# A change to a kernel

A Trainium2 kernel in raw Bass. Each change is traced through the code before it is run; then its result is given, and at the end why.

## The inputs

From the reference program:

~~~python
D_MODEL = 1024
BATCH = 1
SEQ = 1024
DEPTH = 1
D_MIX = 2 * D_MODEL
D_POOL = D_MIX // 2
D_MLSTM = D_MIX - D_POOL
POOL_WINDOWS = (2, 4, 8, 16)
N_POOL_GROUPS = len(POOL_WINDOWS)
POOL_GROUP_DIM = D_POOL // N_POOL_GROUPS
N_HEADS = 4
HEAD_DIM = D_MLSTM // N_HEADS
QKV_BLOCK = 4
N_QKV_BLOCKS = D_MLSTM // QKV_BLOCK
CONV_WIDTH = 5
CHUNK = 128
N_DIRS = 2
EPS = 1e-6
NEG_INF = -1e30
D_MIX_2 = D_MODEL
HEAD_DIM_2 = 64
W_A = D_MIX_2 // 4
W_B = D_MIX_2 // 4
W_C = D_MIX_2 - W_A - W_B
N_HEADS_A = W_A // HEAD_DIM_2
N_Q_HEADS = W_C // HEAD_DIM_2
GQA_GROUP = 4
N_KV_HEADS = N_Q_HEADS // GQA_GROUP
KV_W = N_KV_HEADS * HEAD_DIM_2
CONV_WIDTH_2 = 31
CONV_PAD = CONV_WIDTH_2 // 2
WINDOW = 128
BLOCK = 128
N_BUCKETS = 32
MAX_DISTANCE = 128
LN_EPS = 1e-5
NEG_INF_2 = -1e30
DEEPNORM_ALPHA = (2 * DEPTH) ** 0.25
DEEPNORM_BETA = (8 * DEPTH) ** -0.25
SPLITS = (W_A, W_A, W_A,
          W_B, W_B, W_B,
          W_C, KV_W, KV_W, W_C)
_drawn_inputs = setup_inputs
def setup_inputs(seed=0):
    out = dict(first_inputs(seed))
    for name, value in second_inputs(seed + 1).items():
        if name != "x":
            out[name + "_2"] = value
    return out
def setup_inputs(seed=0):
    import zlib
    import numpy as np
    out = dict(_drawn_inputs(seed))
    spreads = {}
    factors = {'conv_b': 3.953,
     'ln_in_b_2': 2.77,
     'gmlp_ln_g_2': 8.0,
     'gmlp_ln_b_2': 53.043,
     'b_spatial_2': 6.273,
     'conv_b_2': 8.0,
     'conv_ln_g_2': 8.0,
     'conv_ln_b_2': 39.963,
     'attn_sink_2': 64.0,
     'rel_bias_2': 5.475,
     'post_ln_b_2': 2.737}
    for name, (base, spread) in spreads.items():
        noise = np.random.default_rng([zlib.crc32(name.encode()), seed]).standard_normal(out[name].shape)
        drawn = base * np.exp(spread * noise) if base else spread * noise
        out[name] = __import__('jax').numpy.asarray(drawn.astype(out[name].dtype))
    for name, factor in factors.items():
        out[name] = (out[name] * factor).astype(out[name].dtype)
    return out
~~~

## The kernel

This version passes the check below. Parts that the changes do not touch are left out, as marked.

~~~python
from contextlib import ExitStack
import numpy as np
import concourse.bass as bass
from concourse import mybir
F32 = mybir.dt.float32
F32R = mybir.dt.float32r
ALU = mybir.AluOpType
ACT = mybir.ActivationFunctionType
AX_X = mybir.AxisListType.X
P = 128
S = 1024
D = 1024
NT = S // P
KT = D // P
HALF = 512
CW = 256
# ... lines 17 to 82 left out
def build(nc, I, out):
# ... lines 84 to 89 left out
    W_POOL, W_OP, W_MX, W_MZ, W_OM, W_2 = 0, 8, 12, 16, 20, 24
    (W_BA, W_BB, W_AV, W_KV, W_Q0, W_AU, W_AG, W_CG0, W_BG, W_CG1, W_Q1) = range(W_2, W_2 + 11)
    W_O2 = W_2 + 11
# ... lines 93 to 105 left out
    def x2_count(w, i):
        if w - W_2 < 2:
            return X2_GROUPS.index((w - W_2, i)) + 1
        return first[w] - first[W_2] + i + 1
    TAIL = [(c, t) for c in range(2) for t in range(4)] + [(c, t) for t in range(4, NT) for c in range(2)]
    def done(w):
        if w - W_OM in (2, 3):
            return done_out(w - W_OM, NT - 1)
        if w == W_BA:
            return first[W_2] + x2_count(W_BA, 3)
        return first[w + 1]
# ... lines 117 to 130 left out
    with ctx:
# ... lines 132 to 142 left out
        wraw = sb("wraw", [P, KT, CW])
        whi = [sb(f"whi{i}", [P, KT, CW], F32R) for i in range(2)]
        wlo = [sb(f"wlo{i}", [P, KT, CW], F32R) for i in range(2)]
        SL = KT * S
        (u_hi, u_lo, qT0, qT1, kt0, kt1, v0, v1, ST0, ST1, Wb, yt1, tmpj, smzb, h2, Q, y2a, _q, y2b, glu, _h, agb) = region(
            2 * SL,
            [("u_hi", [P, KT, S], F32R), ("u_lo", [P, KT, S], F32R)],
            [("qT0", [P, 2, S], F32), ("qT1", [P, 2, S], F32),
             ("kt0", [P, NT, HD], F32), ("kt1", [P, NT, HD], F32),
             ("v0", [P, NT, AUG], F32), ("v1", [P, NT, AUG], F32),
# ... lines 153 to 210 left out
        def brd(q):
            return wraw[:, q % 4, :].rearrange("p (d t) -> p d t", d=2)
# ... lines 213 to 239 left out
        names = (
            "l_wraw l_cst l_mask l_hot l_rows l_g l_wn l_gb l_wg l_pw0 l_pw1 l_xh0 l_xh1 l_h0 l_h1 l_h2 l_h3 "
            "l_smz l_sml l_br0 l_br1 l_br2 l_br3 l_am l_ln l_rows2 l_rb0 l_rb1 l_kB l_po "
            "o_rel o_band o_h0 o_h1 o_mz0 o_mz1 o_sp0 o_sp1 o_out "
            "w_hi w_lo "
            "t_vec t_x t_gemm t_mix t_bt t_gate t_rows t_hw t_st t_upd t_inter "
            "t_intra t_h t_x2 t_sp t_cv t_vt t_sc t_pt t_pv "
            "v_chain v_vec v_xn v_ulo v_px v_yr v_ylo v_hp v_glu v_conv v_gs v_r v_rif v_cols v_hw v_C "
            "v_tot v_h v_hn v_y1 v_h2 v_lnv v_nmr v_xh v_x2lo v_bnv v_ln2 v_ug v_sp v_yab v_cv2 v_s v_rc "
            "v_o v_cg v_pT v_y2lo v_r2 v_gain v_out "
            "a_rel a_ss a_sd a_uhi a_px a_sz a_yhi a_um a_c a_mz a_bt a_r a_hq a_st a_W a_tmp a_t1 "
            "a_ymhi a_ss2 a_x2hi a_q a_av a_wsT a_glu a_k a_f a_cs "
            "a_p a_pT a_cg a_y2hi a_vt a_out "
            "g_init g_bd g_bdh g_br g_P g_kw g_ymul g_ymlo g_gob g_out g_part g_nm g_sk"
        ).split()
# ... lines 255 to 267 left out
        def feature_tile(w, i):
            return (i % 2, i // 2) if w in (W_POOL, W_BA, W_BB, W_Q1) else (i // 2, i % 2)
# ... lines 270 to 292 left out
        def _(sp_):
            def wt(w):
                name, c, layout = plan[w]
                if w >= 1:
                    sp_.wait_ge(s["w_lo"], w)
                if layout == "o":
                    k = c // 2 * HALF
                    sp_.dma_start(wraw[:, :, :].rearrange("p (k b) n -> p k (b n)", b=2), sources[name][k:k + HALF, :].rearrange("(k p) n -> p k n", p=P)
                                  [:, :, c % 2 * HALF:(c % 2 + 1) * HALF]).then_inc(s["l_wraw"], 16)
                    return
                sp_.dma_start(wraw[:, :, :], sources[name].rearrange("(k p) n -> p k n", p=P)
                              [:, :, c * CW:(c + 1) * CW]).then_inc(s["l_wraw"], 16)
# ... lines 305 to 308 left out
            wt(0)
# ... lines 310 to 335 left out
            wt(1)
            sp_.wait_ge(s["a_rel"], 1)
            sp_.dma_start(row_t.ap(), relst[:, :]).then_inc(s["o_rel"], 16)
            for g in range(4):
# ... lines 340 to 343 left out
                for w in (2 * g + 2, 2 * g + 3):
                    wt(w)
# ... lines 346 to 361 left out
            wt(W_OP + 2)
            for q in range(2):
# ... lines 364 to 366 left out
                wt(W_OP + 3 + q)
            wt(W_OP + 5)
# ... lines 369 to 375 left out
            for w in range(W_OP + 6, W_MZ + 2):
                wt(w)
            for n in range(16):
# ... lines 379 to 382 left out
                if n % 4 == 0:
                    wt(W_MZ + 2 + n // 4)
                if n == 9:
                    sp_.wait_ge(s["v_r"], 1)
                    for d in range(2):
                        for a in range(2):
                            sp_.dma_start(rms8[32 * d:32 * d + 4, a, :],
                                          rp[32 * d:32 * d + 32, a:a + 1]
                                          ).then_inc(s["l_am"], 16)
                if n == 11:
                    sp_.wait_ge(s["v_r"], 2)
                    for d in range(2):
                        sp_.dma_start(rpc[32 * d:32 * d + 32, 0:1],
                                      rms8[32 * d:32 * d + 4, 3, :]).then_inc(s["l_am"], 16)
                if n == 13:
                    sp_.wait_ge(s["v_r"], 3)
                    sp_.dma_start(nm_t.ap(), nM[:, :]).then_inc(s["o_rel"], 16)
            sp_.wait_ge(s["o_mz0"], 128)
            sp_.wait_ge(s["o_mz1"], 128)
            def gate_rows(n):
                dst = smzb[:, :] if n < 12 else smz_last(n - 12)
                j, nh = head_quarter(n)
                sp_.dma_start(dst, smz_d[:, j, nh * HALF:(nh + 1) * HALF]
                              ).then_inc(s["l_smz" if n < 12 else "l_sml"], 16)
            def load_h2(t):
                sp_.dma_start(h2[:, t:t + 2, :], hpool_d[:, t:t + 2, :]).then_inc(s[f"l_h{t // 2}"], 16)
            for n in range(12):
                if n == 0:
                    sp_.wait_ge(s["t_gate"], 1)
                    sp_.wait_ge(s["a_c"], KT)
                else:
                    sp_.wait_ge(s["g_ymul"], n)
                gate_rows(n)
                if n == 8:
                    sp_.wait_ge(s["t_intra"], 48)
                    sp_.wait_ge(s["g_kw"], 3 * 14)
                    load_h2(0)
                    load_h2(4)
                    for k in range(12, 16):
                        gate_rows(k)
            sp_.wait_ge(s["a_W"], NU)
            wt(W_OM + 2)
            sp_.wait_ge(s["t_intra"], NU)
            load_h2(2)
            sp_.wait_ge(s["g_kw"], 4 * 14)
            load_h2(6)
            sp_.dma_start(gob[:, :], I["norm_out_g"].partition_broadcast(P)).then_inc(s["l_ln"], 16)
            sp_.dma_start(lgb[:, :], I["ln_in_g_2"].partition_broadcast(P)).then_inc(s["l_ln"], 16)
            sp_.wait_ge(s["t_h"], 16)
            sp_.dma_start(lbb[:, :], I["ln_in_b_2"].partition_broadcast(P)).then_inc(s["l_ln"], 16)
# ... lines 433 to 440 stand in the diff
            sp_.wait_ge(s["a_ss2"], 2 * NT)
            sp_.dma_start(wsr[:, :, :], I["w_spatial_2"][0].rearrange("h i j -> i h j")).then_inc(s["l_rows2"], 16)
            for h in range(4):
                sp_.dma_start(bsb[64 * (h % 2):64 * (h % 2) + 64, h // 2, :],
                              I["b_spatial_2"][0, h].partition_broadcast(64)).then_inc(s["l_rows2"], 16)
            wt(W_KV)
            wt(W_Q0)
            sp_.wait_ge(s["a_k"], 2)
            sp_.dma_start(kB[64:128, :], kA[0:64, :]).then_inc(s["l_kB"], 16)
            sp_.dma_start(kB[0:64, :], kA[64:128, :]).then_inc(s["l_kB"], 16)
            for w in range(W_AU, W_CG1):
                wt(w)
            sp_.wait_ge(s["o_band"], 16)
            def biases(g, p):
                for i in (2 * p, 2 * p + 1):
                    band = bass.AP(rel_t, (4 * g + i) * P * RELS + P - 1, [[RELS - 1, P], [1, BAND]])
                    sp_.dma_start(rbias[:, i, :], band).then_inc(s[f"l_rb{p}"], 16)
            sp_.wait_ge(s["v_yab"], 4)
            sp_.wait_ge(s["t_sp"], 5)
            for p in range(2):
                biases(0, p)
            wt(W_CG1)
            wt(W_Q1)
            wt(W_O2)
            for p in range(2):
                sp_.wait_ge(s["v_s"], 30 + 2 * p)
                biases(1, p)
            wt(W_O2 + 1)
            sp_.wait_ge(s["t_gemm"], first[W_O2])
            sp_.wait_ge(s["o_sp0"], 48)
            sp_.wait_ge(s["o_sp1"], 80)
            for t in range(NT):
                sp_.dma_start(res[:, t, :], res_d[:, t, :]).then_inc(l_x[t], 16)
            wt(W_O2 + 2)
            sp_.wait_ge(s["t_sc"], 64)
            sp_.dma_start(pog[:, :], I["post_ln_g_2"].partition_broadcast(P)).then_inc(s["l_po"], 16)
            sp_.dma_start(pob[:, :], I["post_ln_b_2"].partition_broadcast(P)).then_inc(s["l_po"], 16)
            wt(W_O2 + 3)
            for t in range(NT):
                if t < LATE_2:
                    sp_.wait_ge(s["g_out"], t + 1)
                else:
                    sp_.wait_ge(s["v_out"], t - LATE_2 + 1)
                sp_.dma_start(out_v[:, t, :], res[:, t, :]).then_inc(s["o_out"], 16)
            sp_.wait_ge(s["o_out"], 16 * NT)
            for i in range(2):
# ... lines 487 to 489 left out
        def _(g_):
            def split(w):
                g_.wait_ge(s["l_wraw"], 16 * (w + 1))
                if w != W_2:
                    if w >= 2:
                        g_.wait_ge(s["t_gemm"], done(w - 2))
                    g_.tensor_copy(whi[w % 2][:, :, :], wraw[:, :, :]).then_inc(s["w_hi"], 1)
                g_.wait_ge(s["w_hi"], w + 1)
                g_.tensor_tensor(wlo[w % 2][:, :, :], wraw[:, :, :], whi[w % 2][:, :, :].bitcast(F32),
                                 ALU.subtract).then_inc(s["w_lo"], 1)
# ... lines 500 to 505 left out
            g_.wait_ge(s["w_hi"], 1)
            for part in range(4):
                ks = slice(2 * part, 2 * part + 2)
                g_.tensor_tensor(wlo[0][:, ks, :], wraw[:, ks, :], whi[0][:, ks, :].bitcast(F32), ALU.subtract
                                 ).then_inc(s["g_part" if part < 3 else "w_lo"], 1)
            g_.wait_ge(s["v_xn"], NT)
            for w in range(1, W_MX + 2):
                split(w)
# ... lines 514 to 522 left out
            for n in range(3):
# ... lines 524 to 527 left out
                split(W_MX + 2 + n)
# ... lines 529 to 553 left out
            def gate_low(n):
# ... lines 555 to 557 left out
                g_.wait_ge(s["a_ymhi"], n + 1)
                g_.tensor_tensor(ym_lo[:, j, sl], y, ym_hi[:, j, sl].bitcast(F32), ALU.subtract
                                 ).then_inc(s["g_ymlo"], 1)
            def units(h):
                g_.wait_ge(s["a_hq"], 12 * h + 8)
                g_.wait_ge(s["v_cols"], 1)
                for n in range(16 * h, 16 * h + 16):
                    _, _, _, ck, _ = unit(n)
                    if n % 16 == 0:
                        g_.wait_ge(s["a_st"], 2 * (h + 1))
                    g_.wait_ge(s["a_W"], n + 1)
                    if n >= 2:
                        g_.wait_ge(s["t_intra"], n - 1)
                    g_.tensor_tensor(Pm[:, n % 2, :], STs[h % 2][:, ck, :], Wb[:, n % 2, :], ALU.mult
                                     ).then_inc(s["g_P"], 1)
                    weighted_keys(n)
                    if n % 2 == 0 and n < 62:
                        masked(n // 2 + 1)
                    if n in GATE_MUL:
                        gate_mul(GATE_MUL[n])
                    if n in GATE_LOW:
                        gate_low(GATE_LOW[n])
            split(W_MX + 5)
            split(W_MX + 6)
            split(W_MX + 7)
            split(W_OM)
            heads_blocks(0)
            g_.wait_ge(s["l_mask"], 16)
            split(W_OM + 1)
            masked(0)
            for h in range(NH):
                if h + 1 < NH:
                    heads_blocks(h + 1)
                units(h)
            for n in range(4 * NH - 5, 4 * NH):
                gate_low(n)
            split(W_OM + 2)
            def gain(t, half):
                g_.wait_ge(s["l_ln"], 48)
                g_.wait_ge(s["a_ss2"], NT * half + t + 1)
                sl = slice(half * HALF, (half + 1) * HALF)
                g_.tensor_tensor(h2[:, t, sl], h2[:, t, sl], gob[:, sl], ALU.mult).then_inc(s["g_gob"], 1)
            for t in range(NT):
                gain(t, 0)
                if t == 6:
                    split(W_OM + 3)
# ... lines 604 to 610 stand in the diff
            g_.wait_ge(s["l_gb"], 32)
            g_.tensor_scalar(nsink[:, :], sink[:, :], -1.0, 1.0, ALU.mult, ALU.mult).then_inc(s["g_sk"], 1)
            for w in range(W_AV, W_CG1 + 1):
                split(w)
            parts = [3]
            def split_part(w, part):
                if part == 0:
                    g_.wait_ge(s["l_wraw"], 16 * (w + 1))
                    g_.wait_ge(s["t_gemm"], done(w - 2))
                ks = slice(2 * part, 2 * part + 2)
                g_.tensor_copy(whi[w % 2][:, ks, :], wraw[:, ks, :]).then_inc(s["g_part"], 1)
                parts[0] += 1
                g_.wait_ge(s["g_part"], parts[0])
                ins = g_.tensor_tensor(wlo[w % 2][:, ks, :], wraw[:, ks, :], whi[w % 2][:, ks, :].bitcast(F32),
                                       ALU.subtract)
                if part == 3:
                    ins.then_inc(s["w_lo"], 1)
            def sinks(x):
                g, _, p, _, _ = pair(x)
                g_.tensor_copy(sp[:, x % 2, :, BAND], nsink[:, 4 * g + 2 * p:4 * g + 2 * p + 2]
                               ).then_inc(s["g_sk"], 1)
            def scale_p(x):
                g, _, _, _, nb = pair(x)
                g_.wait_ge(s["v_rc"], x + 1)
                for i in range(2):
                    row = sp[:, x % 2, i, BAND - nb * P:BAND]
                    g_.tensor_scalar(row, row, rcx[:, x % 2, i:i + 1], 0.5 if g else 1.0, ALU.mult, ALU.mult
                                     ).then_inc(s["g_nm"], 1)
            g_.wait_ge(s["g_sk"], 1)
            g_.wait_ge(s["v_yab"], 4)
            sinks(0)
            sinks(1)
            for x in range(32):
                scale_p(x)
                if x + 2 < 32:
                    sinks(x + 2)
                if x < 4:
                    split_part(W_Q1, x)
                elif 8 <= x < 16 and x % 2:
                    split_part(W_O2, (x - 8) // 2)
                elif x >= 16 and x % 2:
                    split_part(W_O2 + 1 + (x - 16) // 8, x % 8 // 2)
            for part in range(4):
                split_part(W_O2 + 3, part)
            g_.wait_ge(s["l_po"], 32)
            for t in range(LATE_2):
                g_.wait_ge(s["a_out"], t + 1)
# ... lines 658 to 660 left out
        def _(pe):
# ... lines 662 to 682 left out
            def group(w, i, hi, lo, name, value, ks=range(KT), ps=None, whole=True, part=0, parts=1):
                _, _, layout = plan[w]
                wh, wl = whi[w % 2], wlo[w % 2]
# ... lines 686 to 690 left out
                if whole:
                    pe.wait_ge(s["w_lo"], w + 1)
                if ps is None:
                    ps = ring_g(name, value)
                for k in ks:
# ... lines 696 to 709 left out
                    if k == nk - 1:
                        mm.then_inc(s["t_gemm"], 1)
# ... lines 712 to 733 left out
            for k in range(KT):
                if k < 6:
                    pe.wait_ge(s["g_part"], k // 2 + 1)
                else:
                    pe.wait_ge(s["w_lo"], 1)
# ... lines 739 to 947 left out
            def turn_x2(n):
# ... lines 949 to 953 left out
                mm.then_inc(s["t_x2"], 1)
# ... lines 955 to 963 left out
            for k in range(KT):
                pe.wait_ge(s["v_x2lo"], k + 1)
                group(W_BA, 0, x2_hi, x2_lo, "a_glu", 1, ks=range(k, k + 1), ps=ps)
            for w, i in X2_GROUPS[1:4]:
                n = x2_count(W_2 + w, i)
                group(W_2 + w, i, x2_hi, x2_lo, "a_glu", n)
# ... lines 970 to 972 left out
            for k in range(KT):
                pe.wait_ge(s["v_x2lo"], KT + k + 1)
                group(W_BA, 2, x2_hi, x2_lo, "a_glu", 5, ks=range(k, k + 1), ps=ps)
                if k + 11 < 16:
                    turn_x2(k + 11)
            for w, i in X2_GROUPS[5:]:
                n = x2_count(W_2 + w, i)
                group(W_2 + w, i, x2_hi, x2_lo, "a_glu", n)
# ... lines 981 to 1005 left out
                        mm = pe.matmul(ps[64 * (h % 2):64 * (h % 2) + 64, h // 2 * P:(h // 2 + 1) * P],
                                       ones[:, 0:64], wsT[:, h, :], start=True, stop=True)
                    mm.then_inc(s["t_sp"], 1)
            for i in range(4):
                group(W_AU, i, x2_hi, x2_lo, "a_f", i + 1)
            for i in range(4):
                group(W_AG, i, x2_hi, x2_lo, "a_f", 4 + i + 1)
            pe.wait_ge(s["v_ln2"], NT)
            for n in range(4):
                m, hf = n // 2, n % 2
                ps = take(4 + n, "v_sp", n + 3)
                for t in range(4):
                    for e in range(2):
                        mm = pe.matmul(ps[64 * e:64 * e + 64, t * P:(t + 1) * P],
                                       xn[:, 4 * hf + t, (2 * m + e) * 64:(2 * m + e) * 64 + 64],
                                       wsT[:, 2 * m + e, :], start=True, stop=True)
                mm.then_inc(s["t_sp"], 1)
            ring_n[0] = 4
            for i in range(4):
                group(W_CG0, i, x2_hi, x2_lo, "a_f", 8 + i + 1)
                if i == 1:
                    pe.wait_ge(s["v_cv2"], 2 * TAPS2)
                    for b in range(4):
                        ps = take(4 + b, "v_ln2", NT + 2 * b + 2)
                        for k in range(4):
                            t, m = 2 * b + k // 2, k % 2
                            mm = pe.transpose(ps[:, k * P:(k + 1) * P], cacc[:, m, t * P:(t + 1) * P], idn)
                        mm.then_inc(s["t_cv"], 1)
            def pair_scores(x):
                g, n, p, lo, nb = pair(x)
                if x in (0, 1, 16, 17, 24, 25):
                    pe.wait_ge(s["a_q"], {0: 4, 1: 4, 16: 5, 17: 6, 24: 7, 25: 8}[x])
                for i in range(2):
                    ko = 64 * i
                    keys = kA if i == g else kB
                    ps = take(i, "v_s", 2 * x + i + 1)
                    pe.matmul(ps[:, 0:nb * P], qT2[ko:ko + 64, p, n * P:(n + 1) * P],
                              keys[ko:ko + 64, lo * P:(lo + nb) * P], start=True, stop=True).then_inc(s["t_sc"], 1)
            def turn_p(x):
                _, _, _, _, nb = pair(x)
                for i in range(2):
                    pe.wait_ge(s["g_nm"], 2 * x + i + 1)
                    ps = take(4 + i, ("a_pT", "v_pT")[i], x + 1)
                    for b in range(nb):
                        mm = pe.transpose(ps[:, b * P:(b + 1) * P],
                                          sp[:, x % 2, i, BAND - (nb - b) * P:BAND - (nb - b - 1) * P], idn)
                    mm.then_inc(s["t_pt"], 1)
# ... lines 1053 to 1061 stand in the diff
            def side(n, ks=range(KT)):
                b = 2 + n % 2
                if n < 4:
                    w, i, name, value, hi, lo = W_CG1, n, "v_cg", n + 1, x2_hi, x2_lo
                elif n < 8:
                    w, i, name, value, hi, lo = W_Q1, n - 4, "a_q", n + 1, x2_hi, x2_lo
                else:
                    w, i, name, value, hi, lo = W_O2 + (n - 8) // NT, n % NT, "v_r2", n - 7, y2_hi, y2_lo
                if ks[0] == 0:
                    side_bank[n] = take(b, name, value)
                group(w, i, hi, lo, name, value, ks=ks, ps=side_bank[n])
            side_bank = {}
            y2_hi = lambda j: y2(j, 0)
            y2_lo = lambda j: y2(j, 1)
            pe.wait_ge(s["l_kB"], 32)
            pe.wait_ge(s["a_vt"], 4)
            for i in range(2):
                group(W_BG, i, x2_hi, x2_lo, "a_f", 13 + i, ps=take(2 + i, "a_f", 13 + i))
            pe.wait_ge(s["v_ln2"], 2 * NT)
            for n in range(4):
                m, hf = n // 2, n % 2
                ps = take(4 + n, "a_cs", n + 1)
                for k in range(4):
                    mm = pe.transpose(ps[:, k * P:(k + 1) * P], cn[:, 4 * hf + k, m * P:(m + 1) * P], idn)
                mm.then_inc(s["t_cv"], 1)
            for i in range(2, 4):
                group(W_BG, i, x2_hi, x2_lo, "a_f", 13 + i, ps=take(i, "a_f", 13 + i))
            pair_scores(0)
            side(0)
            pair_scores(1)
            side(1)
            for x in range(32):
                if x:
                    weigh(x - 1)
                if x == 16:
                    pe.wait_ge(s["v_y2lo"], 8)
                turn_p(x)
                if x + 2 < 32:
                    pair_scores(x + 2)
                if x < 16:
                    for k in range(3 * x, 3 * x + 3):
                        side(2 + k // KT, range(k % KT, k % KT + 1))
                else:
                    side(8 + x - 16)
            def tail(i):
                c, t = TAIL[i]
                if i == 0:
# ... lines 1109 to 1120 left out
        def _(ve):
# ... lines 1122 to 1134 left out
            def low_u(n):
# ... lines 1136 to 1139 left out
                ve.scalar_tensor_tensor(u_lo[:, j, sl], ps[:, :], VT[:, V_G + j:V_G + j + 1],
                                        u_hi[:, j, sl].bitcast(F32), ALU.mult, ALU.subtract
# ... lines 1142 to 1159 left out
            for g in range(4):
# ... lines 1161 to 1163 left out
                for m in range(2):
# ... lines 1165 to 1175 left out
                    ve.scalar_tensor_tensor(px[:, m, PAD:PAD + S], tot, 1.0 / w, px[:, m, PAD:PAD + S],
                                            ALU.mult, ALU.subtract).then_inc(s["v_px"], 1)
                    ve.wait_ge(s["v_px"], 2 * g + m + 1)
                ve.wait_ge(s["a_sz"], 4 * g + 4)
                for i in range(5):
# ... lines 1181 to 1188 left out
                    if i:
# ... lines 1190 to 1193 left out
                        ve.tensor_tensor(yp_lo[:, 2 * g + dt, sl], yr[:, n % 2, :],
                                         yp_hi[:, 2 * g + dt, sl].bitcast(F32), ALU.subtract
                                         ).then_inc(s["v_ylo"], 1)
                        ve.wait_ge(s["v_ylo"], n + 1)
            for q in range(4):
                for t in range(NT):
# ... lines 1200 to 1204 left out
                    ps = filled(ve, "t_gemm", first[W_OP + q] + t + 1, "v_hp", n + 1)
# ... lines 1206 to 1234 left out
            def rows_stage():
# ... lines 1236 to 1248 left out
                chain(ve.scalar_tensor_tensor(rif[:, 1, :], rif[:, 1, :], 0.0, rl[:, :], ALU.min, ALU.subtract))
                scans(rb, rif[:, 1, :], rz, 0.0, ALU.add, ALU.add)
                chain(ve.tensor_tensor(r4[:, 3, :], rif[:, 0, :], rb[:, :], ALU.subtract))
# ... lines 1252 to 1267 left out
                ve.tensor_tensor(rb[:, :], nM[:, :], rb[:, :], ALU.subtract).then_inc(s["v_r"], 1)
# ... lines 1269 to 1289 left out
            def norm_h(h, t):
                hc = hcs[h % 2]
                ve.tensor_scalar(hc[:, t, :], hc[:, t, :], mv[:, t, 0:1], rs[:, t:t + 1],
                                 ALU.subtract, ALU.mult).then_inc(s["v_hn"], 1)
# ... lines 1294 to 1300 left out
                    ve.scalar_tensor_tensor(y, ps[:, :], VT[:, j:j + 1], y, ALU.mult, ALU.add).then_inc(s["v_y1"], 1)
                    ve.wait_ge(s["v_y1"], 12 + 2 * i + 1)
                    ve.wait_ge(s["l_sml"], 64)
                    ve.tensor_tensor(y, y, smz_last(i), ALU.mult).then_inc(s["v_y1"], 1)
# ... lines 1305 to 1400 left out
            def sum_h(c, t):
# ... lines 1402 to 1405 left out
                ps = filled(ve, "t_gemm", done_out(c, t), "v_h2", summed(c, t))
# ... lines 1407 to 1424 left out
                    ve.wait_ge(s["g_gob"], NT + t + 1)
                else:
                    chain(ve.tensor_tensor(h2[:, t, HALF:D], h2[:, t, HALF:D], gob[:, HALF:D], ALU.mult))
                chain(half_stats(t, 1))
                chain(ve.bn_aggr(mv[:, t, :], bn[:, t, :, :].rearrange("p b s -> p (b s)")))
                ve.tensor_scalar(v1_[:, t:t + 1], mv[:, t, 1:2], v2_[:, t:t + 1], None, ALU.add).then_inc(s["v_lnv"], 1)
            def tile_centre(t):
                chain(ve.scalar_tensor_tensor(h2[:, t, :], h2[:, t, :], mv[:, t, 0:1], lgb[:, :],
                                              ALU.subtract, ALU.mult))
            def tile_scale(t):
                ve.wait_ge(s["a_sd"], 1 + NT + NH + t + 1)
                chain(ve.reciprocal(rs[:, t:t + 1], sd[:, t:t + 1]))
                ve.scalar_tensor_tensor(h2[:, t, :], h2[:, t, :], rs[:, t:t + 1], lbb[:, :],
                                        ALU.mult, ALU.add).then_inc(s["v_xh"], 1)
            def low_x2(n):
                hf, j = n // 8, n % 8
                sl = slice(hf * HALF, (hf + 1) * HALF)
                ps = filled(ve, "t_x2", n + 1, "v_x2lo", n + 1)
                ve.wait_ge(s["a_x2hi"], n + 1)
                ve.tensor_tensor(x2_lo[:, j, sl], ps[:, :], x2_hi[:, j, sl].bitcast(F32), ALU.subtract
                                 ).then_inc(s["v_x2lo"], 1)
            def first_stats(t):
                ve.wait_ge(s["g_gob"], t + 1)
                mark(half_stats(t, 0))
            for t in range(NT):
                sum_h(1, t)
                if t >= 2:
                    first_stats(t - 2)
            for t in range(4):
                sum_h(3, t)
                if t:
                    tile_scale(t - 1)
                else:
                    first_stats(NT - 2)
                    first_stats(NT - 1)
                tile_stats(t)
                tile_centre(t)
            tile_scale(3)
            sum_h(3, 4)
            for n in range(4):
                low_x2(n)
            tile_stats(4)
            tile_centre(4)
            for n in range(4, 8):
                low_x2(n)
            sum_h(3, 5)
# ... lines 1471 to 1476 stand in the diff
                if t > 5:
                    tile_scale(t - 1)
            tile_scale(NT - 1)
            for n in range(8, 16):
                low_x2(n)
            for n in range(4):
                m, nh = feature_tile(W_BB, n)
                ve.wait_ge(s["a_glu"], x2_count(W_BB, n))
                gsl = glu[:, m, PAD2 + nh * HALF:PAD2 + (nh + 1) * HALF]
                ve.tensor_tensor(gsl, gsl, sg[:, n % 2, :], ALU.mult).then_inc(s["v_glu"], 1)
            ve.wait_ge(s["v_glu"], 4)
            ve.wait_ge(s["g_init"], 8)
            def conv2(q0, q1):
                for q in range(q0, q1):
                    for m in range(2):
                        src, acc = glu[:, m, q:q + S], wide[m][:, :]
                        w = VT[:, V_CW2 + 2 * q + m:V_CW2 + 2 * q + m + 1]
                        if q == 0:
                            ins = ve.tensor_scalar(acc, src, w, VT[:, V_CB2 + m:V_CB2 + m + 1], ALU.mult, ALU.add)
                        else:
                            ve.wait_ge(s["v_cv2"], 2 * q + m - 1)
                            dst = cacc[:, m, :] if q == TAPS2 - 1 else acc
                            ins = ve.scalar_tensor_tensor(dst, src, w, acc, ALU.mult, ALU.add)
                        ins.then_inc(s["v_cv2"], 1)
            def row_roots(value):
                for t in range(NT):
                    mark(ve.bn_aggr(mv[:, t, :], bn[:, t, 0, :]))
                ve.wait_ge(s["v_chain"], count[0])
                ve.tensor_scalar(v1_[:, :], mv[:, :, 1], LN_EPS, None, ALU.add).then_inc(s["v_lnv"], 1)
                ve.wait_ge(s["a_sd"], 1 + value)
                chain(ve.reciprocal(rs[:, :], sd[:, :]))
            def low_y2(n):
                src, j, hf = y_tile(n)
                sl = slice(hf * HALF, (hf + 1) * HALF)
                ve.wait_ge(s["a_y2hi"], n + 1)
                ve.tensor_tensor(y2(j, 1)[:, sl], src, y2(j, 0)[:, sl].bitcast(F32), ALU.subtract
                                 ).then_inc(s["v_y2lo"], 1)
            conv2(0, 8)
            ve.wait_ge(s["a_av"], NT)
            for t in range(NT):
                mark(ve.bn_stats(bn[:, t, 0, :], xn[:, t, :]))
            ve.wait_ge(s["v_chain"], count[0])
            row_roots(2 * NT + NH + 1)
            for t in range(NT):
                ve.tensor_scalar(xn[:, t, :], xn[:, t, :], mv[:, t, 0:1], rs[:, t:t + 1],
                                 ALU.subtract, ALU.mult).then_inc(s["v_ln2"], 1)
# ... lines 1523 to 1559 left out
            for t in range(NT):
                ve.tensor_scalar(cn[:, t, :], cv_tile(t), mv[:, t, 0:1], rs[:, t:t + 1],
                                 ALU.subtract, ALU.mult).then_inc(s["v_ln2"], 1)
            def pair_scores(x):
                g, n, p, _, nb = pair(x)
# ... lines 1565 to 1567 left out
                for i in range(2):
# ... lines 1569 to 1572 left out
                    ve.tensor_tensor_reduce(sp[:, x % 2, i, BAND - nb * P:BAND], ps[:, 0:nb * P],
                                            rbias[:, 2 * p + i, off:off + nb * P], 1.0, nsink[:, h:h + 1],
# ... lines 1575 to 1587 left out
            def turned(x):
                nb = pair(x)[4]
                ps = filled(ve, "t_pt", 2 * x + 2, "v_pT", x + 1)
                if x:
                    ve.wait_ge(s["t_pv"], x)
                ve.tensor_copy(pT[:, 1, 0:nb * P], ps[:, 0:nb * P]).then_inc(s["v_pT"], 1)
            def side_out(n):
                if n < 4:
                    m, nh = feature_tile(W_CG1, n)
                    ps = filled(ve, "t_gemm", first[W_CG1] + n + 1, "v_cg", n + 1)
# ... lines 1598 to 1600 left out
                elif n >= 8:
                    c, t = (n - 8) // NT, n % NT
                    ps = filled(ve, "t_gemm", first[W_O2] + n - 7, "v_r2", n - 7)
# ... lines 1604 to 1632 left out
            def final_norm(t):
# ... lines 1634 to 1638 left out
                mark(ve.scalar_tensor_tensor(res[:, t, :], res[:, t, :], mv[:, t, 0:1], pog[:, :],
                                             ALU.subtract, ALU.mult))
# ... lines 1641 to 1650 left out
            for i, (c, t) in enumerate(TAIL):
                ps = filled(ve, "t_gemm", first[W_O2] + 17 + i, "v_r2", 17 + i)
# ... lines 1653 to 1661 left out
        def _(ac):
# ... lines 1663 to 1677 left out
            def high_u(n):
                hf, j = n // 8, n % 8
                ps = filled(ac, "t_x", n + 1, "v_ulo", n + 1)
                ac.activation(u_hi[:, j, hf * HALF:(hf + 1) * HALF], ps[:, :], ACT.Copy,
                              scale=VT[:, V_G + j:V_G + j + 1]).then_inc(s["a_uhi"], 1)
            def pooled(g, i):
                m, nh = feature_tile(2 * g, i)
                ps = filled(ac, "t_gemm", first[2 * g] + i + 1, "a_px", 4 * g + i + 1)
                ac.activation(px[:, m, PAD + nh * HALF:PAD + (nh + 1) * HALF], ps[:, :], ACT.Copy
# ... lines 1687 to 1691 left out
            ac.wait_ge(s["l_wraw"], 16)
            ac.activation(whi[0][:, :, :], wraw[:, :, :], ACT.Copy).then_inc(s["w_hi"], 1)
# ... lines 1694 to 1703 left out
            for g in range(4):
# ... lines 1705 to 1708 left out
                if g == 0:
                    ps = filled(ac, "t_vec", 3, "a_rel", 1)
                    ac.activation(relst[:, :], ps[0:8, :], ACT.Copy).then_inc(s["a_rel"], 1)
# ... lines 1712 to 1714 left out
                for i in range(4):
                    m, nh = i // 2, i % 2
                    ps = filled(ac, "t_gemm", first[2 * g + 1] + i + 1, "a_sz", 4 * g + i + 1)
                    ac.activation(sz[:, m, nh * HALF:(nh + 1) * HALF], ps[:, :], ACT.Silu).then_inc(s["a_sz"], 1)
                for i in range(4):
                    n = 4 * g + i
                    ac.wait_ge(s["v_yr"], n + 1)
                    ac.activation(yp_hi[:, 2 * g + i // 2, (i % 2) * HALF:(i % 2 + 1) * HALF], yr[:, n % 2, :],
                                  ACT.Copy).then_inc(s["a_yhi"], 1)
# ... lines 1724 to 1726 left out
            def bt_copy(n):
                for b in range(2):
                    ps = filled(ac, "t_bt", 2 * n + b + 1, "a_bt", 2 * n + b + 1)
                    ac.activation(bt[:, n, 4 * b:4 * b + 4, :], ps[:, :].rearrange("p (j c) -> p j c", j=4), ACT.Copy
                                  ).then_inc(s["a_bt"], 1)
            for h in range(NH):
                for i in range(4):
                    m, nh = i // 2, i % 2
                    ps = filled(ac, "t_gemm", first[W_MX + h] + i + 1, "a_um", 4 * h + i + 1)
                    ac.activation(um[:, 2 * h + m, nh * HALF:(nh + 1) * HALF], ps[:, :], ACT.Copy
# ... lines 1737 to 1744 left out
            for n in range(16):
# ... lines 1746 to 1748 left out
                ps = filled(ac, "t_gemm", first[W_MZ] + n + 1, "a_mz", n + 1)
# ... lines 1750 to 1752 left out
                if n == 1:
                    ps = filled(ac, "t_bt", 7, "a_bt", 7)
                    ac.wait_ge(s["g_init"], 6)
                    ac.activation(ga[:, :, 0:16], ps[:, 0:2 * P].rearrange("p (j g) -> p j g", j=16), ACT.Copy
                                  ).then_inc(s["a_bt"], 1)
                    for b in range(2):
                        ps = filled(ac, "t_bt", 8 + b, "a_bt", 8 + b)
                        ac.activation(Amat[:, 4 * b:4 * b + 4, :], ps[:, :].rearrange("p (j c) -> p j c", j=4),
                                      ACT.Copy, scale=HD ** -0.5).then_inc(s["a_bt"], 1)
                if n == 3:
                    for nh in range(2):
                        ps = filled(ac, "t_bt", 10 + nh, "a_bt", 10 + nh)
                        ac.activation(gsum[:, nh * HALF:(nh + 1) * HALF], ps[:, :], ACT.Copy).then_inc(s["a_bt"], 1)
# ... lines 1766 to 1770 left out
            def evac_features(h, i):
# ... lines 1772 to 1779 left out
                if i < 4:
                    m, nh = i // 2, i % 2
                    ac.activation(qTs[h % 2][:, m, nh * HALF:(nh + 1) * HALF], ps[:, :], ACT.Copy
                                  ).then_inc(s["a_hq"], 1)
                elif i < 8:
                    ac.activation(kts[h % 2][:, t:t + 2, :], pv, ACT.Copy).then_inc(s["a_hq"], 1)
                else:
                    ac.activation(vs[h % 2][:, t:t + 2, 0:HD], pv, ACT.Copy).then_inc(s["a_hq"], 1)
            def evac_scores(h, b):
# ... lines 1789 to 1791 left out
                ac.activation(STs[h % 2][:, 4 * b:4 * b + 4, :], ps[:, :].rearrange("p (c t) -> p c t", c=4), ACT.Copy
                              ).then_inc(s["a_st"], 1)
            def spread(q):
# ... lines 1795 to 1797 left out
                else:
                    ac.wait_ge(s["o_rel"], 32)
                    ac.wait_ge(s["w_lo"], W_OM + 2)
# ... lines 1801 to 1810 left out
            def turned_h(n):
# ... lines 1812 to 1815 left out
                ac.activation(yts[n % 2][:, :], ps[:, :], ACT.Copy, scale=VT[:, j:j + 1]).then_inc(s["a_t1"], 1)
            def skip_part(n):
# ... lines 1818 to 1820 left out
                ac.activation(yt_last(n - 12), cc[:, j, nh * HALF:(nh + 1) * HALF], ACT.Copy,
                              scale=VT[:, V_SK + j:V_SK + j + 1]).then_inc(s["a_t1"], 1)
            def high_y(n):
# ... lines 1824 to 1830 left out
                ac.activation(ym_hi[:, j, nh * HALF:(nh + 1) * HALF], y, ACT.Copy).then_inc(s["a_ymhi"], 1)
# ... lines 1832 to 1836 left out
            def units(h):
                weight(16 * h)
                for n in range(16 * h, 16 * h + 16):
# ... lines 1840 to 1845 left out
                    if p:
# ... lines 1847 to 1850 left out
                        ac.activation(tmps[p % 2][:, d, :], ps[:, 0:AUG], ACT.Copy, scale=cols[:, 0, r:r + 1]
# ... lines 1852 to 1869 left out
                        turned_h(4 * (h - 1) + TURN[m])
            for i in range(12):
                evac_features(0, i)
            ac.wait_ge(s["v_r"], 3)
            ac.activation(r4[:, 0, :], nM[:, :], ACT.Exp, bias=rpc[:, 0:1]).then_inc(s["a_r"], 1)
            ac.activation(r4[:, 1, :], rb[:, :], ACT.Exp).then_inc(s["a_r"], 1)
            ac.activation(r4[:, 2, :], r4[:, 3, :], ACT.Exp, bias=rpc[:, 1:2]).then_inc(s["a_r"], 1)
            ac.activation(rpc[:, 2:3], rpc[:, 0:1], ACT.Exp, bias=rpc[:, 1:2]).then_inc(s["a_r"], 1)
            for q in range(4):
                spread(q)
            for b in range(2):
                evac_scores(0, b)
            ac.wait_ge(s["v_cols"], 1)
            for h in range(NH):
                units(h)
            ac.wait_ge(s["v_lnv"], NH)
            root(sd[:, :], v1_[:, :])
            for n in range(4 * NH - 4, 4 * NH):
                high_y(n)
            def square_h(t, half=1):
                if not (t or half):
                    ac.wait_ge(s["t_h"], 16)
                ac.wait_ge(s["v_h2"], summed(2 * half + 1, t))
                if t or half:
                    ac.wait_ge(s["a_ss2"], NT * half + t)
                ac.activation(sqj[:, 0:HALF], h2[:, t, half * HALF:(half + 1) * HALF], ACT.Square,
                              accum_out=(ss, ssb)[half][:, t:t + 1]).then_inc(s["a_ss2"], 1)
            def root_h(t):
                ac.wait_ge(s["v_lnv"], NH + t + 1)
                root(sd[:, t:t + 1], v1_[:, t:t + 1])
            def high_x2(*ns):
                for n in ns:
                    hf, j = n // 8, n % 8
                    ps = filled(ac, "t_x2", n + 1, "v_x2lo", n + 1)
                    ac.activation(x2_hi[:, j, hf * HALF:(hf + 1) * HALF], ps[:, :], ACT.Copy
                                  ).then_inc(s["a_x2hi"], 1)
            def glu_part(w, i):
                n = x2_count(w, i)
                m, nh = feature_tile(w, i)
                ps = filled(ac, "t_gemm", first[W_2] + n, "a_glu", n)
                if w == W_BA:
                    ac.activation(glu[:, m, PAD2 + nh * HALF:PAD2 + (nh + 1) * HALF], ps[:, :], ACT.Copy
                                  ).then_inc(s["a_glu"], 1)
                else:
                    if i >= 2:
                        ac.wait_ge(s["v_glu"], i - 1)
# ... lines 1916 to 1932 stand in the diff
                    glu_part(W_BA, 0)
                if t == 6:
                    glu_part(W_BA, 1)
            glu_part(W_BB, 0)
            glu_part(W_BB, 1)
            high_x2(*range(8, 16))
            for i in range(2, 4):
                glu_part(W_BA, i)
            for i in range(2, 4):
                glu_part(W_BB, i)
            for t in range(NT):
                ps = filled(ac, "t_gemm", first[W_AV] + t + 1, "a_av", t + 1)
                ac.activation(xn[:, t, :], ps[:, 0:CW], ACT.Gelu_apprx_tanh).then_inc(s["a_av"], 1)
            for n in range(4):
                ps = filled(ac, "t_gemm", first[W_KV] + n + 1, "a_k" if n < 2 else "a_vt", n % 2 + 1)
                sl = slice((n % 2) * HALF, (n % 2 + 1) * HALF)
                if n < 2:
                    ac.activation(kA[:, sl], ps[:, :], ACT.Copy).then_inc(s["a_k"], 1)
                else:
                    ac.activation(qT2[:, 0, sl], ps[:, :], ACT.Copy).then_inc(s["a_vt"], 1)
                if n == 1:
                    ac.wait_ge(s["v_lnv"], NH + NT + 1)
                    root(sd[:, :], v1_[:, :])
            ps = filled(ac, "t_vt", 1, "a_wsT", 1)
            ac.wait_ge(s["v_glu"], 4)
            ac.activation(wsT[:, :, :], ps[:, :].rearrange("p (h i) -> p h i", h=4), ACT.Copy).then_inc(s["a_wsT"], 1)
            for b in range(2):
                ps = filled(ac, "t_vt", b + 2, "a_vt", 3 + b)
                ac.activation(vt[:, 4 * b:4 * b + 4, :], ps[:, :].rearrange("p (t c) -> p t c", t=4), ACT.Copy
                              ).then_inc(s["a_vt"], 1)
            def queries(w, i, value):
                m, nh = feature_tile(w, i)
                ps = filled(ac, "t_gemm", first[w] + i + 1, "a_q", value)
                ac.activation(qT2[:, m, nh * HALF:(nh + 1) * HALF], ps[:, :], ACT.Copy, scale=-HD2 ** -0.5
                              ).then_inc(s["a_q"], 1)
            def features(w, i, dst, base, f):
                m, nh = feature_tile(w, i)
                ps = filled(ac, "t_gemm", first[w] + i + 1, "a_f", base + i + 1)
                ac.activation(dst[:, m, nh * HALF:(nh + 1) * HALF], ps[:, :], f).then_inc(s["a_f"], 1)
            def high_y2(n):
                src, j, hf = y_tile(n)
                if n < 8:
                    ac.wait_ge(s["v_yab"], n + 1)
                else:
                    ac.wait_ge(s["v_o"], piece(n - 8)[3] + 1)
                ac.activation(y2(j, 0)[:, hf * HALF:(hf + 1) * HALF], src, ACT.Copy).then_inc(s["a_y2hi"], 1)
            for i in range(4):
# ... lines 1980 to 2005 left out
            def weights(x):
                nb = pair(x)[4]
                ac.wait_ge(s["g_sk"], x + 2)
                for i in range(2):
                    ac.wait_ge(s["v_s"], 2 * x + i + 1)
                    row = sp[:, x % 2, i, BAND - nb * P:BAND + 1]
                    ac.activation(row, row, ACT.Exp, scale=-1.0, bias=nm[:, x % 2, i:i + 1],
                                  accum_out=smx[:, x % 2, i:i + 1]).then_inc(s["a_p"], 1)
            def turned(x):
                nb = pair(x)[4]
                ps = filled(ac, "t_pt", 2 * x + 1, "a_pT", x + 1)
                if x:
                    ac.wait_ge(s["t_pv"], x)
                ac.activation(pT[:, 0, 0:nb * P], ps[:, 0:nb * P], ACT.Copy).then_inc(s["a_pT"], 1)
            def side_out(n):
                if n < 4:
                    m, nh = feature_tile(W_CG1, n)
                    ps = filled(ac, "t_gemm", first[W_CG1] + n + 1, "v_cg", n + 1)
# ... lines 2024 to 2042 left out
            for t in range(NT):
                ac.wait_ge(s["v_lnv"], NH + NT + 2 + t + 1)
                root(sd[:, t:t + 1], v1_[:, t:t + 1])
                if t < LATE_2:
                    ac.wait_ge(s["v_gain"], t + 1)
                    ac.activation(res[:, t, :], res[:, t, :], ACT.Copy, scale=rs[:, t:t + 1]).then_inc(s["a_out"], 1)
# ... lines 2049 to 2068 left out
~~~

## The check

Each version is built for the chip and then run in the instruction-level simulator with its race detector on. The run must end, and the outputs must be finite and agree with the reference within bounds. A version can fail by a data race, a semaphore race, a deadlock, NaN or inf, wrong values, a read of memory that it has not written, or a refusal by the build. The simulator fills memory that was never written with NaN and refuses most reads of bytes that still belong to an earlier tile. The race detector takes semaphore waits and drains, with what follows from them, as order. Queue order serves between TensorE's matmuls and transposes, except in the row-tile case below; on another engine it does not order a compute instruction's write after an earlier compute instruction's read, whatever the distance. It also counts as data races, when nothing orders them, two engines on one PSUM bank and 32-partition quadrant, reads included; two matmuls from different row tiles of one tiling mode into one bank and quadrant; and two Pool instructions in which different Q7 cores both read or both write the same 16 partitions, the cores being counted from each operand's start partition. A wait on an engine's compute instruction covers its earlier compute instructions. Most reads of SBUF or PSUM bytes last written under another tensor's name are refused, padding included.

## Change 1, to the kernel above

~~~diff
--- before.py
+++ after.py
@@ -433,8 +433,8 @@
             wt(W_OM + 3)
             wt(W_2)
             for t in range(NT):
-                if t == 5:
-                    wt(W_2 + 1)
+                if t == 4:
+                    wt(W_BB)
                 sp_.wait_ge(s["v_xh"], t + 1)
                 sp_.dma_start(res_d[:, t, :], h2[:, t, :]).then_inc(s["o_sp0" if t < 3 else "o_sp1"], 16)
             wt(W_AV)
@@ -604,7 +604,6 @@
             for t in range(GAINS):
                 gain(t, 1)
             split(W_2)
-            split(W_BB)
             g_.wait_ge(s["o_sp0"], 48)
             g_.memset(glu[:, :, 0:PAD2], 0.0).then_inc(s["g_init"], 1)
             g_.memset(glu[:, :, PAD2 + S:GPAD], 0.0).then_inc(s["g_init"], 1)
@@ -1053,9 +1052,10 @@
             def weigh(x):
                 g, _, _, lo, nb = pair(x)
                 ps = take(6 + x % 2, "v_o", x + 1)
-                for i in range(2):
-                    pe.wait_ge(s[("a_pT", "v_pT")[i]], x + 1)
-                    for b in range(nb):
+                pe.wait_ge(s["a_pT"], x + 1)
+                pe.wait_ge(s["v_pT"], x + 1)
+                for b in range(nb):
+                    for i in range(2):
                         mm = pe.matmul(ps[64 * i:64 * i + 64, 0:P], vt[:, lo + b, g * HD2:(g + 1) * HD2],
                                        pT[:, i, b * P:(b + 1) * P], start=(b == 0), stop=(b == nb - 1))
                 mm.then_inc(s["t_pv"], 1)
@@ -1471,6 +1471,9 @@
             tile_scale(4)
             sum_h(3, 6)
             sum_h(3, 7)
+            ve.wait_ge(s["w_hi"], W_BB + 1)
+            ve.tensor_tensor(wlo[W_BB % 2][:, :, :], wraw[:, :, :], whi[W_BB % 2][:, :, :].bitcast(F32), ALU.subtract
+                             ).then_inc(s["w_lo"], 1)
             for t in range(5, NT):
                 tile_stats(t)
                 tile_centre(t)
@@ -1916,17 +1919,21 @@
                     ac.activation(sg[:, i % 2, :], ps[:, :], ACT.Sigmoid).then_inc(s["a_glu"], 1)
             for t in range(NT):
                 square_h(t, 0)
+            def high_w(w):
+                ac.wait_ge(s["l_wraw"], 16 * (w + 1))
+                ac.wait_ge(s["t_gemm"], done(w - 2))
+                ac.activation(whi[w % 2][:, :, :], wraw[:, :, :], ACT.Copy).then_inc(s["w_hi"], 1)
             for t in range(4):
                 square_h(t)
                 root_h(t)
             square_h(4)
-            ac.wait_ge(s["l_wraw"], 16 * (W_2 + 1))
-            ac.wait_ge(s["t_gemm"], done(W_2 - 2))
-            ac.activation(whi[W_2 % 2][:, :, :], wraw[:, :, :], ACT.Copy).then_inc(s["w_hi"], 1)
+            high_w(W_BA)
             high_x2(*range(8))
             root_h(4)
             for t in range(5, NT):
                 square_h(t)
+                if t == 5:
+                    high_w(W_BB)
                 root_h(t)
                 if t == 5:
                     ac.wait_ge(s["o_sp0"], 48)
~~~

### Trace

1. Hunks in order.
 - Sync: the load of weight W_BB (index 25, since W_2 = 24) moves from t == 5 to t == 4. It touches wraw, l_wraw and w_lo.
 - Pool: `split(W_BB)` is removed. With it go its waits on l_wraw >= 416 and t_gemm >= done(23), and its writes of whi[1] and wlo[1].
 - PE `weigh`: both waits come first and the loops over b and i are swapped. Banks 6 and 7, pT, t_pv.
 - DVE: a new wait on w_hi >= 26, then the wlo[1] subtraction, which increments w_lo.
 - ACT: `high_w(W_BA)` replaces three inline lines. `high_w(W_BB)` is new, after `square_h(5)`, and writes whi[1] and increments w_hi.

2. Sync load. `wt(25)` waits w_lo >= 25. That count is Pool's `split(W_2)`, which waits w_hi >= 25, ACT's copy. So both readers of wraw for weight 24 have finished before the DMA overwrites it. The stores for t = 0..3 came before and need only v_xh >= 4, which `tile_scale(3)` gives. The earlier load no longer needs v_xh >= 5.

3. ACT `high_w(25)`. It waits l_wraw >= 416 and t_gemm >= done(23) = done_out(3, 7). The second frees whi[1] from its last PE readers. The copy is SBUF F32 into F32R, the same form as weight 24.
 Could ACT block for ever there? Gemm (3, 7) needs banks that earlier DVE sums release. `sum_h(3, 5)`, `sum_h(3, 6)` and `sum_h(3, 7)` need no later ACT work on the printed lines. `square_h(5)` needs only the sum of tile 5. `root_h(4)` needs `tile_stats(4)`, already issued. No cycle is seen; the PE lines that issue the out gemms are left out.

4. DVE subtraction. w_hi >= 26 carries ACT's l_wraw wait and its done(23) wait, so wraw has landed and wlo[1] is free. Both inputs start at partition 0, and one F32R output in SBUF is legal. DVE waits after `sum_h(3, 7)`, and ACT reaches `high_w(25)` without tile_stats(5), so this pair does not lock. PE's W_BB groups wait w_lo >= 26, which comes from this instruction.

5. Counts from several engines. w_hi: ACT makes 25 and 26, then Pool makes 27 in `split(W_AV)`. That split waits l_wraw >= 432, whose DMA waited w_lo >= 26, whose DVE instruction waited w_hi >= 26. w_lo: Pool 25, the DMA of weight 25, ACT 26, DVE 26, the DMA of weight 26, Pool 27. Each increment follows the last, so no wait can be met by a different one. wraw is not overwritten before DVE has read it, by the same chain.

6. PE `weigh`. For i = 0 the output is partitions 0..63, for i = 1 partitions 64..127, at the same columns. With nb = 2 the order is (b0,i0), (b0,i1), (b1,i0), (b1,i1). Two groups are open at once in one bank. The Trainium skill's PSUM page says that a starting matmul clears bits only over the quadrants that it writes. Quadrants 0-1 and 2-3 are disjoint, so the start for i = 1 does not clear the bits for i = 0. Both contract over 128 rows, so no different row tiles meet. t_pv sits on the last matmul and covers the earlier ones. `turned` on ACT and DVE waits t_pv >= x before rewriting pT, which still covers both halves. Waiting v_pT sooner needs DVE's `turned(x)`, fed by t_pt, which PE issued earlier.

7. Removed Pool block. What stands after it on Pool: `g_.wait_ge(s["o_sp0"], 48)` and `g_.memset(glu[:, :, 0:PAD2], 0.0)`, then the pad at the far end. Whose bytes are these? glu is one of the names carved from the big region that also holds h2. It has two rows of S plus pads, over 8 KiB per partition, so it reaches into a third 4 KiB tile of h2. o_sp0 counts exactly the stores of h2 tiles 0, 1 and 2 (48 = 3 × 16). ACT takes the same wait before its glu writes. So glu lies over h2 tiles 0..2. The offsets themselves are in left-out lines.

8. Who else reads h2 tiles 0..2 after `tile_scale`? PE's `turn_x2(0..7)`, the half hf = 0, must turn tiles 0..3 into PSUM for `high_x2` and `low_x2`. Its body is left out, but normalised h2 is the only printed source of x2. What ordered the memsets after those transposes before the change?
 - `split(W_BB)` waited l_wraw >= 416. That DMA was issued at t == 5, after v_xh >= 5, which is `tile_scale(4)`.
 - On DVE, `tile_scale(4)` stands after `low_x2(0..7)`, each of which is filled from t_x2 >= n + 1. So all eight transposes had finished before Pool passed.

9. What orders them now? Pool's last waits before the memset:
 - `gain`: l_ln, a_ss2; these precede the transposes.
 - `split(24)`: l_wraw >= 400 and w_hi >= 25.
 - o_sp0 >= 48: stores of tiles 0..2, after v_xh >= 3.
 v_xh >= 3 is `tile_scale(2)`. Turn 0 needs tile 3 as well, so no t_x2 count follows from it.

10. Could w_hi >= 25 imply the transposes? It comes from `high_w(W_BA)`, which waits t_gemm >= done(22) = done_out(2, 7). ACT issues it before `high_x2(*range(8))`. If PE issued turns 0..7 before gemm (2, 7), eight full-bank outputs would wait for `high_x2`, which sits behind ACT's wait for gemm (2, 7), and that gemm would have no bank of the eight left. The passing kernel has that same ACT order and ends, so at least the last turns come after gemm (2, 7). w_hi >= 25 therefore cannot cover them all. Every turn of that half reads tiles 0..2, so turn 7 alone is enough.

11. Result of that place: Pool's memset writes of glu pads and PE's transpose reads of h2 tiles 0..2 have no semaphore path between them. ACT's own glu writes do not suffer, because `high_x2(*range(8))` on ACT waited t_x2 before them. Pool has no such wait. In time, Pool's subtraction for weight 24 may delay the memset past the reads, but for this pair the detector takes only waits and drains, with what follows from them, as order. If the memset does come first, PE reads bytes written under the name glu.

12. Weighing. The weight hand-over, the counters and the `weigh` reorder hold on the printed lines. The removed `split(W_BB)` also held the glu pad memsets behind v_xh >= 5 and so behind t_x2 >= 8, and nothing printed replaces that. The forecast is a data race between Pool's memset of glu and PE's transposes of h2, the remaining doubt being the left-out region offsets and the body of `turn_x2`.

Verdict before the run: it fails with a data race (chance of passing: 17 in 100).

### Result

The version failed with a data race.

~~~text
RaceCondition: Single-core race (core 0)
WRITE(glu) without proper synchronization with prior op READ(h2) which is PE instruction #3032, but this WRITE is only synchronized with PE instructions through #3031.
Prior Instruction I-5184 :  PE Matmult wait:S[v_y1]>=13 out=[dt.float32@wide1_set+512:[[1024, 128], [1, 128]]] in=[dt.float32@cst_set:[[240, 128], [1, 128]], dt.float32@h2_set:[[8192, 128], [1, 128]]] start_tensor_calc=True stop_tensor_calc=True is_transpose=True tile_size=(128, 128) tile_position=(0, 0) 
Current Instruction I-1007 :  PL Memset wait:S[o_sp0]>=48 out=[dt.float32@glu_set:[[2108, 128], [1054, 2], [1, 15]]] mode=Const constant=0  update:S[g_init]++1
~~~

## Trying a fix

Steps 9 to 11 found this. I-1007 is Pool's `glu` pad memset, waiting `o_sp0` >= 48; PE #3032 (I-5184) is a transpose reading `h2`, likely `turn_x2`'s first. Cover stops at #3031. `t_x2` >= 8 before both memsets supplies the missing order.

~~~diff
--- before.py
+++ after.py
@@ -606,4 +606,5 @@
             split(W_2)
             g_.wait_ge(s["o_sp0"], 48)
+            g_.wait_ge(s["t_x2"], 8)
             g_.memset(glu[:, :, 0:PAD2], 0.0).then_inc(s["g_init"], 1)
             g_.memset(glu[:, :, PAD2 + S:GPAD], 0.0).then_inc(s["g_init"], 1)
~~~

Eight counts of `t_x2` cover the first-half turns, so both memsets follow their reads of `h2`. The old `split(W_BB)` implied this same wait, and those turns need nothing that Pool issues later, so no deadlock is seen. No count changes. The remaining doubt is a fault hidden behind this one: the interleaved groups in `weigh`, or some left-out line that leaned on the removed split. A pass is likely. Chance of passing: 87 in 100.

The patched version passed the check.

The run confirms that eight counts of `t_x2` close the reported race and that the build stays free of deadlock; the patched version was not run on a chip. It cures the fault with the order that the removed split used to imply, and keeps every hunk of the change. The body of `turn_x2` is left out. If each turn takes one 128-column block of h2 and glu starts where h2 does, the first count alone would order the memsets, and the other seven are more than this race needs. Neither the `weigh` reorder nor the hand-over of W_BB was tested alone.

## Why change 1 failed

Engines run in parallel and only semaphores order them, as the Trainium skill's architecture page says; a write into bytes that another engine still reads must be ordered after those reads, by its own wait or by what earlier waits imply. Before the change, Pool's l_wraw wait in `split(W_BB)` carried that order through the DMA and DVE. A chip is exposed too: zeros landing before the transposes would corrupt x2. Whether its timing ever allows that was not run.

The trace in hindsight. The forecast was right, with the true cause. Steps 8 and 9 decided it. Step 9's remark that the a_ss2 waits "precede the transposes" rests on GAINS, which is not printed; a gain of tile 5 or later would have carried ACT's `high_x2(*range(8))`. Step 10 argued from an unseen PE order and bank use; the message bears out its conclusion and goes further, since coverage stops before a read of the first 128 columns of h2, likely turn 0. The last clause of step 10, that turn 7 alone is enough, does not hold: the pads are elements 0..14, 1039..1068 and 2093..2107 of glu, so, if glu starts where h2 does, they meet only columns 0..59 of tiles 0..2. Turn 7 shares the tiles but not those bytes, if it takes the last 128 columns of each tile. The overlap of glu with h2, inferred in step 7 from o_sp0, is settled by the message. The patched version keeps the hand-over of weight W_BB and the reordered `weigh`, so both stand in the simulator.

To carry over. When a block of work moves from one engine to another, list what its waits implied through DMA and other engines, and check that every later instruction on the old engine is still ordered, directly or through other waits, after the earlier accesses that it conflicts with.
